# A change to a kernel

A Trainium2 kernel in raw Bass for eight cores. Each change is traced through the code before it is run; then its result is given, and at the end why.

## The inputs

From the reference program:

~~~python
D_MODEL = 2048
BATCH = 8
SEQ = 2048
DEPTH = 1
GRID_W = 64
Q_BLOCK = 128
A_HEADS = 8
A_HEAD_DIM = 64
A_V_DIM = 2 * A_HEAD_DIM
A_WIDTH = A_HEADS * A_V_DIM
B_HEADS = 8
B_KV_HEADS = 2
B_GROUP = B_HEADS // B_KV_HEADS
B_HEAD_DIM = 128
B_WIDTH = B_HEADS * B_HEAD_DIM
ROPE_SECTION = B_HEAD_DIM // 2
ROPE_THETA = 10000.0
N_BRANCHES = 2
IN_SIZES = (
    A_HEADS * 2 * A_HEAD_DIM,
    A_HEADS * 2 * A_HEAD_DIM,
    A_WIDTH,
    A_WIDTH,
    B_HEADS * B_HEAD_DIM,
    B_KV_HEADS * B_HEAD_DIM,
    B_KV_HEADS * B_HEAD_DIM,
    B_WIDTH,
    N_BRANCHES * D_MODEL,
)
IN_COLS = sum(IN_SIZES)
NORM_EPS = 1e-6
def setup_inputs(seed: int = 0) -> dict:
    key = jax.random.key(seed)
    ks = jax.random.split(key, 16)
    f32 = jnp.float32
    def gain(k, n):
        return (jnp.ones((DEPTH, n), f32) + 0.01 * jax.random.normal(k, (DEPTH, n), f32))
    return {
        "x": jax.random.normal(ks[0], (BATCH, SEQ, D_MODEL), f32),
        "norm_g": gain(ks[1], D_MODEL),
        "w_in": jax.random.normal(ks[2], (DEPTH, D_MODEL, IN_COLS), f32) * D_MODEL ** -0.5,
        "a_lambda_q1": 0.1 * jax.random.normal(ks[3], (DEPTH, A_HEAD_DIM), f32),
        "a_lambda_k1": 0.1 * jax.random.normal(ks[4], (DEPTH, A_HEAD_DIM), f32),
        "a_lambda_q2": 0.1 * jax.random.normal(ks[5], (DEPTH, A_HEAD_DIM), f32),
        "a_lambda_k2": 0.1 * jax.random.normal(ks[6], (DEPTH, A_HEAD_DIM), f32),
        "a_subln_g": gain(ks[7], A_V_DIM),
        "b_qnorm_g": gain(ks[8], B_HEAD_DIM),
        "b_knorm_g": gain(ks[9], B_HEAD_DIM),
        "w_proj_a": jax.random.normal(ks[10], (DEPTH, A_WIDTH, D_MODEL), f32) * A_WIDTH ** -0.5,
        "w_proj_b": jax.random.normal(ks[11], (DEPTH, B_WIDTH, D_MODEL), f32) * B_WIDTH ** -0.5,
        "w_out": jax.random.normal(ks[12], (DEPTH, D_MODEL, D_MODEL), f32) * D_MODEL ** -0.5,
        "final_g": jnp.ones((D_MODEL,), f32) + 0.01 * jax.random.normal(ks[13], (D_MODEL,), f32),
    }
~~~

## The kernel

This version passes the check below. Parts that the changes do not touch are left out, as marked.

~~~python
import math
from contextlib import ExitStack
import numpy as np
import concourse.bass as bass
import concourse.mybir as mybir
from concourse.bass_utils import run_bass_kernel_spmd
F32 = mybir.dt.float32
BF16 = mybir.dt.bfloat16
U8 = mybir.dt.uint8
AF = mybir.ActivationFunctionType
ALU = mybir.AluOpType
AX = mybir.AxisListType
S = 2048
D = 2048
KC = 16
NB = 16
BS = 512
TB = 4
HS = 1024
INC = 10752
OFF_AQ, OFF_AK, OFF_AV, OFF_AG = 0, 1024, 2048, 3072
OFF_BQ, OFF_BK, OFF_BV, OFF_BG, OFF_GM = 4096, 5120, 5376, 5632, 6656
EPS = 1e-6
GRID_W = 64
NROW = BS // GRID_W
LAM_INIT = 0.8 - 0.6 * math.exp(0.0)
NW = 5
NDELTA = (2 * S - 128 - 512) // 128 + 1
SCRB = 54784
SEMS = ("sm", "xt", "pj", "vt", "sc", "pv", "ep", "nr", "gt", "ot",
        "xb", "pa", "ex", "er", "nm", "sg", "rn",
        "ut", "pd", "vv", "st", "eo", "ro", "mg", "rs", "fo",
        "dc0", "dcid", "dx0", "dx1", "dabt", "dbm", "daug", "dqx", "dkx", "drope",
        "dwout", "dfg", "do0", "do1") + tuple(f"dw{i}" for i in range(NW))
class Counts:
    def __init__(self, sems, known):
        self.sems = sems
        self.total = {}
        self.value = {}
        self.known = known
    def up(self, name, key, by=1):
        self.total[name] = self.total.get(name, 0) + by
        self.value[(name, key)] = self.total[name]
        return self.sems[name], by
    def of(self, name, key):
        return self.sems[name], (self.known[(name, key)] if self.known else 1)
class Eng:
    def __init__(self, eng):
        self.eng = eng
        self.seen = {}
    def wait_ge(self, sem, value):
        if self.seen.get(id(sem), 0) < value:
            self.seen[id(sem)] = value
            self.eng.wait_ge(sem, value)
def weight_order():
    out = []
    for h in range(8):
        out += [("A", h, x) for x in "qkvg"]
    for gk in range(2):
        out += [("B", gk, "k"), ("B", gk, "v")]
        for hq in range(4):
            out += [("B", gk * 4 + hq, "q"), ("B", gk * 4 + hq, "g")]
    for half in range(2):
        for c in range(16):
            out += [("E", half, c, x) for x in "abyz"]
    return out
def program(nc, known):
    def din(name, shape):
        return nc.dram_tensor(name, list(shape), F32, kind="ExternalInput").ap()
    x_d = din("x", [S, D])
    win_d = din("w_in", [D, INC])
    wpa_d = din("w_proj_a", [1024, D])
    wpb_d = din("w_proj_b", [1024, D])
    wout_d = din("w_out", [D, D])
    pcol_d = din("pcol", [128, 19])
    lamv_d = din("lamv", [128, 256])
    fg_d = din("fgb", [128, D])
    cid_d = din("cident", [128, 384])
    cbias_d = din("cbias", [128, 2 * 896])
    abt_d = din("abt", [128, 8 * NDELTA])
    qaug_d = din("qaug", [128, S])
    kaug_d = din("kaug", [128, S])
    crope_d = din("crope", [128, 256])
    out_d = nc.dram_tensor("out", [S, D], F32, kind="ExternalOutput").ap()
    stack = ExitStack()
    sems = {n: stack.enter_context(nc.semaphore("s_" + n)) for n in SEMS}
    C = Counts(sems, known)
    up, of = C.up, C.of
    def sb(name, shape, dt):
        return nc.alloc_sbuf_tensor(name, list(shape), dt).ap()
    uT = sb("uT", [128, KC * S], BF16)
    uT3 = uT.rearrange("p (k s) -> p k s", k=KC)
    oag = sb("oag", [128, 8 * S], BF16)
    oag3 = oag.rearrange("p (k s) -> p k s", k=8)
    obg = sb("obg", [128, 8 * S], BF16)
    obg3 = obg.rearrange("p (k s) -> p k s", k=8)
    wsl = sb("wsl", [128, NW * KC * 128], BF16)
    wsl4 = wsl.rearrange("p (n k c) -> p n k c", n=NW, k=KC)
    CID = sb("cid", [128, 384], BF16)
    ident = CID[:, 0:128]
    ones = CID[:, 128:256]
    swapm = CID[:, 256:384]
    PCOL = sb("pcol_s", [128, 19], F32)
    LAMV = sb("lamv_s", [128, 256], F32)
    SMALL = sb("small", [128, 64], F32)
    SSQ = sb("ssq", [128, 4 * NB], F32)
    LPROD = sb("lprod", [128, 128], F32)
    SCR = sb("scr", [128, SCRB], U8)
    gcol = PCOL[:, 0:16]
    sub_col = PCOL[:, 16:17]
    gains = {"q": PCOL[:, 17:18], "k": PCOL[:, 18:19]}
    prod, ev, lam = SMALL[:, 0:2], SMALL[:, 2:4], SMALL[:, 4:5]
    neglam, sub08 = SMALL[:, 5:6], SMALL[:, 6:7]
    PSA = nc.alloc_psum_tensor("psA", [128, 2048], F32).ap()
    PSB = nc.alloc_psum_tensor("psB", [128, 2048], F32).ap()
    PS = [(PSA if j < 4 else PSB)[:, (j % 4) * 512:(j % 4 + 1) * 512] for j in range(8)]
    def ps_bf(j):
        return PS[j][:, 0:256].bitcast(BF16)
    def pair(b):
        return PSA[:, b * 512:(b + 2) * 512]
    place = [0]
    def carve(nbytes, dt):
        ap = SCR[:, place[0]:place[0] + nbytes]
        place[0] += (nbytes + 31) // 32 * 32
        assert place[0] <= SCRB
        return ap.bitcast(dt)
    xs = [carve(D * 4, F32) for _ in range(2)]
    xb = [carve(D * 2, BF16) for _ in range(2)]
    junk = carve(D * 2, BF16)
    place[0] = 0
    QX = [carve(S * 2, BF16) for _ in range(2)]
    KX = [carve(S * 2, BF16) for _ in range(2)]
    vvA = carve(S * 2, BF16)
    sgA = carve(S * 2, BF16)
    Bm = carve(2 * 896 * 2, BF16)
    ABT = carve(8 * NDELTA * 4, F32)
    PPA = [carve(2 * BS * 2, BF16) for _ in range(2)]
    off_T = place[0]
    T = [carve(BS * 4, F32) for _ in range(8)]
# ... lines 140 to 142 left out
    SQ = SCR[:, off_T:off_T + S * 2].bitcast(BF16)
    SK = SCR[:, off_T + 4096:off_T + 4096 + S * 2].bitcast(BF16)
# ... lines 145 to 151 left out
    ROPE = carve(256 * 4, F32)
    rope3 = ROPE.rearrange("p (a b) -> p a b", a=4)
    PPB = [carve(2 * BS * 2, BF16) for _ in range(2)]
# ... lines 155 to 158 left out
    rsB = [carve(BS * 4, F32) for _ in range(2)]
# ... lines 160 to 170 left out
    FG = wsl[:, 0:2 * D].bitcast(F32)
    JK = wsl[:, 2 * D:3 * D]
    worder = weight_order()
    wslot = {k: i % NW for i, k in enumerate(worder)}
    def wo(kc):
        return (oag3 if kc < 8 else obg3)[:, kc % 8, :]
    TILES = [(qb, kb) for qb in range(TB) for kb in range(NB)]
    heads_b = [(gk, gk * 4 + hq, hq == 0) for gk in range(2) for hq in range(4)]
    def tensor_program(eng):
        pe = Eng(eng)
        g = [0]
        freed = {}
        def bank():
            j = g[0] % 2
            g[0] += 1
            if j in freed:
                pe.wait_ge(*of(*freed[j]))
            return j
        def proj(name, sem, tb, freed_by):
            j = bank()
            pe.wait_ge(*of("dw%d" % wslot[name], name))
            pe.wait_ge(*of("ut", (tb * 4 + 3, 3)))
            for kc in range(KC):
                r = eng.matmul(PS[j][:, :], lhsT=wsl4[:, wslot[name], kc, :],
                               rhs=uT3[:, kc, tb * BS:(tb + 1) * BS], start=(kc == 0), stop=(kc == KC - 1))
            r.then_inc(*up(sem, (name, tb)))
            freed[j] = freed_by
            return j
        pe.wait_ge(*of("dcid", 0))
        for nb in range(NB):
            pe.wait_ge(*of("xb", nb))
            for g4 in range(4):
                j = bank()
                for i in range(4):
                    kc = g4 * 4 + i
                    r = eng.transpose(ps_bf(j)[:, i * 128:(i + 1) * 128], xb[nb % 2][:, kc * 128:(kc + 1) * 128], ident)
                r.then_inc(*up("xt", (nb, g4)))
                freed[j] = ("ut", (nb, g4))
        for h in range(8):
            if h:
                pe.wait_ge(*of("er", (h - 1, 3)))
            for x, sem in (("q", "pa"), ("k", "pd"), ("v", "pa")):
                for tb in range(TB):
                    proj(("A", h, x), "pj", tb, (sem, (("A", h, x), tb)))
            for tb in range(TB):
                j = bank()
                pe.wait_ge(*of("pa", (("A", h, "v"), tb)))
                for i in range(4):
                    t0 = tb * BS + i * 128
# ... lines 220 to 222 left out
            for tb in range(TB):
                proj(("A", h, "g"), "pj", tb, ("sg", (("A", h, "g"), tb)))
            pe.wait_ge(*of("dqx", h))
            pe.wait_ge(*of("dkx", h))
            pe.wait_ge(*of("dbm", 0))
            pe.wait_ge(*of("vv", ("A", h, TB - 1)))
            pe.wait_ge(*of("sg", (("A", h, "g"), TB - 1)))
            npair = [0]
            pair_user = {}
            def next_pair():
                p = npair[0] % 2
                npair[0] += 1
                if p in pair_user:
                    pe.wait_ge(*of(*pair_user[p]))
                return p, (2, 3) if p == 0 else (0, 1)
# ... lines 238 to 251 left out
            def pvsm(i, qb, kb):
                pe.wait_ge(*of("ex", ("A", h, i)))
                if kb == 0 and (h or qb):
                    pe.wait_ge(*of("eo", (h, qb - 1) if qb else (h - 1, 3)))
                    pe.wait_ge(*of("ep", (h, qb - 1) if qb else (h - 1, 3)))
                for m in range(2):
                    p_ap = PPA[i % 2][:, m * BS:(m + 1) * BS]
                    eng.matmul(PS[4 + m][:, :], lhsT=vvA[:, kb * 128:(kb + 1) * 128], rhs=p_ap,
                               start=(kb == 0), stop=(kb == NB - 1))
                    r = eng.matmul(PS[6 + m][:, :], lhsT=ones, rhs=p_ap, start=(kb == 0), stop=(kb == NB - 1))
                r.then_inc(*up("pv", ("A", h, i)))
            def epi2(qb):
                p, banks = next_pair()
                pe.wait_ge(*of("st", (h, qb)))
                eng.matmul(PS[banks[0]][:, :], lhsT=ones, rhs=sqA, start=True, stop=True).then_inc(*up("nr", ("A", h, qb)))
                pair_user[p] = ("er", (h, qb))
# ... lines 268 to 279 left out
            def normrope(name):
                for tb in range(TB):
                    proj(name, "pj", tb, ("rn", (name, tb)))
                    pe.wait_ge(*of("st", (name, tb)))
                    if (name, tb) != (("B", 0, "k"), 0):
                        pe.wait_ge(*of("ro", nr_before[0]))
                        pe.wait_ge(*of("rs", nr_before[0]))
                    if tb == 0 and h:
                        pe.wait_ge(*of("ex", ("B", h - 1, 31)))
                    eng.matmul(PS[2][:, :], lhsT=ones, rhs=sqB[tb % 2], start=True, stop=True)
                    eng.matmul(PS[3][:, :], lhsT=swapm, rhs=kp[tb % 2], start=True, stop=True).then_inc(*up("nr", (name, tb)))
                    nr_before[0] = (name, tb)
# ... lines 292 to 337 left out
        for half in range(2):
            for c in range(16):
                for tb in range(2):
# ... lines 341 to 345 left out
                    elif n == 0:
                        pe.wait_ge(*of("ex", ("B", 7, 31)))
                        pe.wait_ge(*of("eo", ("B", 7, 3)))
                    b0 = 4 * (n % 2)
# ... lines 350 to 376 left out
    def scalar_program(eng):
        act = Eng(eng)
        act.wait_ge(*of("sm", "prod"))
        eng.activation(out=ev, in_=prod, func=AF.Exp).then_inc(*up("er", "ev"))
        for nb in range(NB):
            ss, ln, rr = (SSQ[:, k * NB + nb:k * NB + nb + 1] for k in range(3))
            act.wait_ge(*of("dx%d" % (nb % 2), nb))
            if nb:
                act.wait_ge(*of("nm", (nb - 1, 0)))
            eng.activation(out=junk, in_=xs[nb % 2], func=AF.Square, accum_out=ss).then_inc(*up("nm", (nb, 0)))
            act.wait_ge(*of("nm", (nb, 0)))
            eng.activation(out=ln, in_=ss, func=AF.Ln, scale=1.0 / D, bias=EPS).then_inc(*up("nm", (nb, 1)))
            act.wait_ge(*of("nm", (nb, 1)))
            eng.activation(out=rr, in_=ln, func=AF.Exp, scale=-0.5).then_inc(*up("nm", (nb, 2)))
            act.wait_ge(*of("nm", (nb, 2)))
            if nb >= 2:
                act.wait_ge(*of("xt", (nb - 2, 3)))
            eng.activation(out=xb[nb % 2], in_=xs[nb % 2], func=AF.Copy, scale=rr).then_inc(*up("xb", nb))
        def silu(name, em, sgx):
            for tb in range(TB):
                j = em[tb % 2]
                act.wait_ge(*of("pj", (name, tb)))
                if tb >= 2:
                    act.wait_ge(*of("sg", (name, tb - 2)))
                eng.activation(out=j, in_=PS[bank_of[(name, tb)]][:, :], func=AF.Exp, scale=-1.0).then_inc(*up("nm", (name, tb, 0)))
                act.wait_ge(*of("nm", (name, tb, 0)))
                eng.activation(out=j, in_=j, func=AF.Ln, bias=1.0).then_inc(*up("nm", (name, tb, 1)))
                act.wait_ge(*of("nm", (name, tb, 1)))
                eng.activation(out=j, in_=j, func=AF.Exp, scale=-1.0).then_inc(*up("nm", (name, tb, 2)))
        act.wait_ge(*of("ut", (NB - 1, 3)))
        for h in range(8):
            if h:
                act.wait_ge(*of("dqx", h - 1))
                act.wait_ge(*of("ro", (h - 1, 3)))
            for tb in range(TB):
                act.wait_ge(*of("pj", (("A", h, "q"), tb)))
                eng.activation(out=SQ[:, tb * BS:(tb + 1) * BS], in_=PS[bank_of[(("A", h, "q"), tb)]][:, :], func=AF.Copy,
                               scale=float(2.0 ** (h - 2))).then_inc(*up("pa", (("A", h, "q"), tb)))
            for tb in range(TB):
                act.wait_ge(*of("pj", (("A", h, "v"), tb)))
                eng.activation(out=vTA[:, tb * BS:(tb + 1) * BS], in_=PS[bank_of[(("A", h, "v"), tb)]][:, :],
                               func=AF.Copy).then_inc(*up("pa", (("A", h, "v"), tb)))
            silu(("A", h, "g"), emA, sgA)
            act.wait_ge(*of("dabt", 0))
            def exps(i, qb, kb):
                delta = qb * BS - kb * 128
                acol = h * NDELTA + (delta + S - 128) // 128
                b0 = pair_of[("A", h, i)]
                act.wait_ge(*of("sc", ("A", h, i)))
                if i >= 2:
                    act.wait_ge(*of("pv", ("A", h, i - 2)))
                eng.activation(out=PPA[i % 2], in_=pair(b0), func=AF.Exp, scale=float(2.0 ** (-(h + 1))),
                               bias=ABT[:, acol:acol + 1]).then_inc(*up("ex", ("A", h, i)))
            def epi1(qb):
                act.wait_ge(*of("pv", ("A", h, qb * 16 + 15)))
                if qb:
                    act.wait_ge(*of("ro", (h, qb - 1)))
                act.wait_ge(*of("vt", ("A", h, TB - 1)))
                act.wait_ge(*of("dqx", h))
                for m, rr in ((0, r1A), (1, r2A)):
                    eng.activation(out=rr, in_=PS[6 + m][:, :], func=AF.Ln).then_inc(*up("ep", (h, qb) if m else (h, qb, 0)))
                    act.wait_ge(*of("ep", (h, qb) if m else (h, qb, 0)))
                    eng.activation(out=rr, in_=rr, func=AF.Exp, scale=-1.0).then_inc(*up("rs", (h, qb, m)))
            def epi2(qb):
                act.wait_ge(*of("nr", ("A", h, qb)))
                act.wait_ge(*of("vt", ("A", h, TB - 1)))
                eng.activation(out=rsA, in_=PS[pair_of[("An", h, qb)]][:, :], func=AF.Ln, scale=1.0 / 128,
                               bias=EPS).then_inc(*up("er", (h, qb)))
                act.wait_ge(*of("er", (h, qb)))
                eng.activation(out=rsA, in_=rsA, func=AF.Exp, scale=-0.5).then_inc(*up("rn", (h, qb)))
            for i, (qb, kb) in enumerate(TILES):
                exps(i, qb, kb)
# ... lines 449 to 455 left out
        for gk, h, first in heads_b:
            def normrope(name):
                for tb in range(TB):
                    act.wait_ge(*of("pj", (name, tb)))
                    if raw_before[tb % 2] is not None:
                        act.wait_ge(*of("st", raw_before[tb % 2]))
                    eng.activation(out=raw[tb % 2], in_=PS[bank_of[(name, tb)]][:, :], func=AF.Copy).then_inc(*up("rn", (name, tb)))
                    act.wait_ge(*of("nr", (name, tb)))
                    if raw_before[tb % 2] is not None:
                        act.wait_ge(*of("ro", raw_before[tb % 2]))
                    eng.activation(out=rsB[tb % 2], in_=PS[2][:, :], func=AF.Ln, scale=1.0 / 128, bias=EPS).then_inc(*up("rs", (name, tb)))
                    act.wait_ge(*of("rs", (name, tb)))
                    eng.activation(out=rsB[tb % 2], in_=rsB[tb % 2], func=AF.Exp, scale=-0.5).then_inc(*up("xb", (name, tb)))
                    raw_before[tb % 2] = (name, tb)
            if h == 0:
                raw_before = [None, None]
            if first:
                normrope(("B", gk, "k"))
                for tb in range(TB):
                    act.wait_ge(*of("pj", (("B", gk, "v"), tb)))
                    if gk:
                        act.wait_ge(*of("vt", ("B", gk - 1, tb)))
                    eng.activation(out=vTB[:, tb * BS:(tb + 1) * BS], in_=PS[bank_of[(("B", gk, "v"), tb)]][:, :],
                                   func=AF.Copy).then_inc(*up("pa", (("B", gk, "v"), tb)))
            normrope(("B", h, "q"))
            silu(("B", h, "g"), emB, sgB)
            for p in range(33):
                if p < 32:
# ... lines 484 to 486 left out
                    eng.activation(out=PPB[p % 2], in_=pair(2 if p % 2 == 0 else 0), func=AF.Exp,
                                   scale=128.0 ** -0.5).then_inc(*up("ex", ("B", h, p)))
                if p and p % 8 == 0:
                    qb = p // 8 - 1
                    act.wait_ge(*of("pv", ("B", h, p - 1)))
                    if h or qb:
                        act.wait_ge(*of("eo", ("B", h, qb - 1) if qb else ("B", h - 1, 3)))
                    eng.activation(out=r1B, in_=PS[6 + qb % 2][:, :], func=AF.Ln).then_inc(*up("ep", ("B", h, qb)))
                    act.wait_ge(*of("ep", ("B", h, qb)))
                    eng.activation(out=r1B, in_=r1B, func=AF.Exp, scale=-1.0).then_inc(*up("nm", ("B", h, qb)))
        act.wait_ge(*of("eo", ("B", 7, 3)))
        act.wait_ge(*of("pv", ("B", 7, 31)))
        for n in range(64):
# ... lines 500 to 503 left out
            act.wait_ge(*of("pj", (("E", half, c, "a"), tb)))
            eng.activation(out=sa[n % 2], in_=PS[b0][:, :], func=AF.Sigmoid).then_inc(*up("gt", (n, 0)))
            act.wait_ge(*of("pj", (("E", half, c, "b"), tb)))
            eng.activation(out=sbt[n % 2], in_=PS[b0 + 1][:, :], func=AF.Sigmoid).then_inc(*up("gt", n))
        act.wait_ge(*of("pj", (("E", 1, 15, "z"), 1)))
        for ts in range(NB):
            ss, ln, rr = (SSQ[:, k * NB + ts:k * NB + ts + 1] for k in (3, 1, 2))
            act.wait_ge(*of("fo", (ts, 3)))
            if ts:
                act.wait_ge(*of("nm", ("E", ts - 1, 0)))
            eng.activation(out=JK, in_=xh[ts % 2], func=AF.Square, accum_out=ss).then_inc(*up("nm", ("E", ts, 0)))
            act.wait_ge(*of("nm", ("E", ts, 0)))
            eng.activation(out=ln, in_=ss, func=AF.Ln, scale=1.0 / D, bias=EPS).then_inc(*up("nm", ("E", ts, 1)))
            act.wait_ge(*of("nm", ("E", ts, 1)))
            eng.activation(out=rr, in_=ln, func=AF.Exp, scale=-0.5).then_inc(*up("nm", ("E", ts, 2)))
    def vector_program(eng):
        dve = Eng(eng)
        dve.wait_ge(*of("dc0", 1))
        eng.tensor_tensor(out=LPROD[:, :], in0=LAMV[:, 0:128], in1=LAMV[:, 128:256], op=ALU.mult).then_inc(*up("sm", "lprod"))
        dve.wait_ge(*of("sm", "lprod"))
        eng.reduce_sum(out=prod, in_=LPROD.rearrange("p (a b) -> p a b", a=2), axis=AX.X).then_inc(*up("sm", "prod"))
        dve.wait_ge(*of("er", "ev"))
        eng.tensor_tensor(out=lam, in0=SMALL[:, 2:3], in1=SMALL[:, 3:4], op=ALU.subtract).then_inc(*up("sm", "lam"))
        dve.wait_ge(*of("sm", "lam"))
        eng.tensor_scalar(out=neglam, in0=lam, scalar1=LAM_INIT, scalar2=-1.0, op0=ALU.add, op1=ALU.mult).then_inc(*up("sm", "neglam"))
        eng.tensor_scalar(out=sub08, in0=sub_col, scalar1=1.0 - LAM_INIT, scalar2=None, op0=ALU.mult).then_inc(*up("sm", "sub08"))
        for nb in range(NB):
            for g4 in range(4):
                dve.wait_ge(*of("xt", (nb, g4)))
                eng.tensor_tensor(out=uT3[:, g4 * 4:(g4 + 1) * 4, nb * 128:(nb + 1) * 128],
                                  in0=ps_bf((nb * 4 + g4) % 2).rearrange("p (a b) -> p a b", a=4),
                                  in1=gcol[:, g4 * 4:(g4 + 1) * 4].unsqueeze(2).to_broadcast([128, 4, 128]),
                                  op=ALU.mult).then_inc(*up("ut", (nb, g4)))
        def silu(name, em, sgx):
            for tb in range(TB):
                dve.wait_ge(*of("nm", (name, tb, 2)))
                eng.tensor_tensor(out=sgx[:, tb * BS:(tb + 1) * BS], in0=PS[bank_of[(name, tb)]][:, :], in1=em[tb % 2],
                                  op=ALU.mult).then_inc(*up("sg", (name, tb)))
        dve.wait_ge(*of("sm", "sub08"))
        for h in range(8):
            if h:
                dve.wait_ge(*of("dkx", h - 1))
                dve.wait_ge(*of("ro", (h - 1, 3)))
            for tb in range(TB):
                dve.wait_ge(*of("pj", (("A", h, "k"), tb)))
                eng.tensor_copy(out=SK[:, tb * BS:(tb + 1) * BS],
                                in_=PS[bank_of[(("A", h, "k"), tb)]][:, :]).then_inc(*up("pd", (("A", h, "k"), tb)))
            for tb in range(TB):
                dve.wait_ge(*of("vt", ("A", h, tb)))
                eng.tensor_copy(out=vvA[:, tb * BS:(tb + 1) * BS], in_=ps_bf(bank_of[("A", h, tb)])).then_inc(*up("vv", ("A", h, tb)))
            silu(("A", h, "g"), emA, sgA)
            dve.wait_ge(*of("dkx", h))
            for qb in range(TB):
                dve.wait_ge(*of("pv", ("A", h, qb * 16 + 15)))
# ... lines 558 to 562 left out
                dve.wait_ge(*of("rs", (h, qb, 0)))
                eng.tensor_tensor(out=t1A, in0=t1A, in1=r1A, op=ALU.mult).then_inc(*up("fo", (h, qb, 1)))
                dve.wait_ge(*of("eo", (h, qb)))
                dve.wait_ge(*of("rs", (h, qb, 1)))
                eng.tensor_tensor(out=t2A, in0=t2A, in1=r2A, op=ALU.mult).then_inc(*up("fo", (h, qb, 2)))
                dve.wait_ge(*of("fo", (h, qb, 2)))
                eng.scalar_tensor_tensor(out=r1A, in0=t2A, scalar=neglam, in1=t1A, op0=ALU.mult,
                                         op1=ALU.add).then_inc(*up("fo", (h, qb, 3)))
                dve.wait_ge(*of("fo", (h, qb, 3)))
                eng.tensor_tensor(out=sqA, in0=r1A, in1=r1A, op=ALU.mult).then_inc(*up("st", (h, qb)))
                dve.wait_ge(*of("rn", (h, qb)))
                eng.tensor_tensor(out=t1A, in0=r1A, in1=rsA, op=ALU.mult).then_inc(*up("fo", (h, qb, 4)))
                dve.wait_ge(*of("fo", (h, qb, 4)))
                eng.scalar_tensor_tensor(out=oag3[:, h, qb * BS:(qb + 1) * BS], in0=t1A, scalar=sub08,
                                         in1=sgA[:, qb * BS:(qb + 1) * BS], op0=ALU.mult,
                                         op1=ALU.mult).then_inc(*up("ro", (h, qb)))
        dve.wait_ge(*of("ro", (7, 3)))
        dve.wait_ge(*of("drope", 0))
        for gk, h, first in heads_b:
            def normrope(name, dst):
                gain = gains[name[2]]
                for tb in range(TB):
                    s = tb % 2
                    dve.wait_ge(*of("rn", (name, tb)))
                    if nr_before[s] is not None:
                        dve.wait_ge(*of("nr", nr_before[s]))
                        dve.wait_ge(*of("ro", nr_before[s]))
                    eng.tensor_scalar(out=kp[s], in0=raw[s], scalar1=gain, scalar2=None, op0=ALU.mult).then_inc(*up("fo", (name, tb, 0)))
                    eng.tensor_tensor(out=sqB[s], in0=raw[s], in1=raw[s], op=ALU.mult).then_inc(*up("st", (name, tb)))
                    dve.wait_ge(*of("nr", (name, tb)))
                    dve.wait_ge(*of("fo", (name, tb, 0)))
# ... lines 594 to 596 left out
                    for half in range(2):
# ... lines 598 to 604 left out
                        eng.tensor_tensor(out=ra[ps_, :].rearrange("p (a b) -> p a b", b=64),
                                          in0=kp[s][ps_, :].rearrange("p (a b) -> p a b", b=64), in1=ct,
                                          op=ALU.mult).then_inc(*up("fo", (name, tb, 1 + 2 * half)))
                        eng.tensor_tensor(out=rb[ps_, :].rearrange("p (a b) -> p a b", b=64),
                                          in0=PS[3][ps_, :].rearrange("p (a b) -> p a b", b=64), in1=st,
                                          op=ALU.mult).then_inc(*up("fo", (name, tb, 2 + 2 * half)))
                    dve.wait_ge(*of("fo", (name, tb, 4)))
                    eng.tensor_tensor(out=ra, in0=ra, in1=rb, op=ALU.add).then_inc(*up("fo", (name, tb, 5)))
                    dve.wait_ge(*of("fo", (name, tb, 5)))
                    dve.wait_ge(*of("xb", (name, tb)))
                    eng.tensor_tensor(out=dst[:, tb * BS:(tb + 1) * BS], in0=ra, in1=rsB[s],
                                      op=ALU.mult).then_inc(*up("ro", (name, tb)))
                    nr_before[s] = (name, tb)
            if h == 0:
                nr_before = [None, None]
            if h:
                dve.wait_ge(*of("sc", ("B", h - 1, 31)))
            if first:
                normrope(("B", gk, "k"), kT)
                for tb in range(TB):
                    dve.wait_ge(*of("vt", ("B", gk, tb)))
                    eng.tensor_copy(out=vvB[:, tb * BS:(tb + 1) * BS], in_=ps_bf(bank_of[("B", gk, tb)])).then_inc(*up("vv", ("B", gk, tb)))
            normrope(("B", h, "q"), qT)
            silu(("B", h, "g"), emB, sgB)
            for qb in range(TB):
                dve.wait_ge(*of("pv", ("B", h, qb * 8 + 7)))
                dve.wait_ge(*of("nm", ("B", h, qb)))
                if h or qb:
                    dve.wait_ge(*of("eo", ("B", h, qb - 1) if qb else ("B", h - 1, 3)))
                eng.tensor_tensor(out=t1B, in0=PS[4 + qb % 2][:, :], in1=r1B, op=ALU.mult).then_inc(*up("fo", ("B", h, qb)))
                dve.wait_ge(*of("fo", ("B", h, qb)))
                eng.tensor_tensor(out=obg3[:, h, qb * BS:(qb + 1) * BS], in0=t1B, in1=sgB[:, qb * BS:(qb + 1) * BS],
                                  op=ALU.mult).then_inc(*up("eo", ("B", h, qb)))
        for n in range(64):
            half, c, tb = n // 32, n // 2 % 16, n % 2
            b0 = 4 * (n % 2)
            dve.wait_ge(*of("gt", n))
            dve.wait_ge(*of("pj", (("E", half, c, "y"), tb)))
            eng.tensor_tensor(out=sa[n % 2], in0=PS[b0 + 2][:, :], in1=sa[n % 2], op=ALU.mult).then_inc(*up("fo", ("E", n, 0)))
            dve.wait_ge(*of("pj", (("E", half, c, "z"), tb)))
            eng.tensor_tensor(out=sbt[n % 2], in0=PS[b0 + 3][:, :], in1=sbt[n % 2], op=ALU.mult).then_inc(*up("fo", ("E", n, 1)))
            dve.wait_ge(*of("fo", ("E", n, 1)))
            dst = (mT0 if half == 0 else uT3)[:, c, tb * BS:(tb + 1) * BS]
            eng.tensor_tensor(out=dst, in0=sa[n % 2], in1=sbt[n % 2], op=ALU.add).then_inc(*up("mg", n))
        dve.wait_ge(*of("dfg", 0))
        for ts in range(NB):
            t = xh[ts % 2]
            dve.wait_ge(*of("dx%d" % (ts % 2), ("E", ts)))
            for q in range(4):
                dve.wait_ge(*of("ot", (ts, q)))
                eng.tensor_tensor(out=t[:, q * 512:(q + 1) * 512], in0=PS[4 * (ts % 2) + q][:, :], in1=t[:, q * 512:(q + 1) * 512],
                                  op=ALU.add).then_inc(*up("fo", (ts, q)))
            dve.wait_ge(*of("fo", (ts, 3)))
            dve.wait_ge(*of("nm", ("E", ts, 2)))
            eng.scalar_tensor_tensor(out=t, in0=t, scalar=SSQ[:, 2 * NB + ts:2 * NB + ts + 1], in1=FG, op0=ALU.mult,
                                     op1=ALU.mult).then_inc(*up("rs", ("E", ts)))
    def gpsimd_program(eng):
        pool = Eng(eng)
        eng.dma_start(out=CID[:, :], in_=cid_d[:, :]).then_inc(*up("dcid", 0, 16))
        def weights(i):
            name = worder[i]
            slot = i % NW
            if i >= NW:
                before = worder[i - NW]
                pool.wait_ge(*of("pj", (before, 1 if before[0] == "E" else TB - 1)))
            if name[0] == "E":
                c = name[2]
                col = {"a": OFF_GM, "b": OFF_GM + D, "y": 0, "z": 0}[name[3]] + c * 128
                src = {"a": win_d, "b": win_d, "y": wpa_d, "z": wpb_d}[name[3]][:, col:col + 128]
            else:
                col = {("A", "q"): OFF_AQ, ("A", "k"): OFF_AK, ("A", "v"): OFF_AV, ("A", "g"): OFF_AG,
                       ("B", "q"): OFF_BQ, ("B", "k"): OFF_BK, ("B", "v"): OFF_BV, ("B", "g"): OFF_BG}[(name[0], name[2])]
                col += name[1] * 128
                src = win_d[:, col:col + 128]
            kcn = 8 if name[0] == "E" and name[3] in "yz" else KC
            eng.dma_start(out=wsl4[:, slot, 0:kcn, :],
                          in_=src.rearrange("(k p) c -> p k c", p=128)).then_inc(*up("dw%d" % slot, name, 16))
        for i in range(NW):
            weights(i)
        pool.wait_ge(*of("ut", (NB - 1, 3)))
        pool.wait_ge(*of("xb", NB - 1))
        eng.dma_start(out=Bm, in_=cbias_d[:, :]).then_inc(*up("dbm", 0, 16))
        for m in range(2):
            eng.dma_start(out=QX[m], in_=qaug_d[:, :]).then_inc(*up("daug", ("q", m), 16))
            eng.dma_start(out=KX[m], in_=kaug_d[:, :]).then_inc(*up("daug", ("k", m), 16))
        for i in range(NW, len(worder)):
            weights(i)
        pool.wait_ge(*of("pj", (("E", 1, 15, "z"), 1)))
        for kc in range(KC):
            eng.dma_start(out=wo(kc), in_=wout_d[kc * 128:(kc + 1) * 128, :]).then_inc(*up("dwout", 0, 16))
    def sync_program(eng):
        sp = Eng(eng)
        eng.dma_start(out=PCOL[:, :], in_=pcol_d[:, :]).then_inc(*up("dc0", 0, 16))
        eng.dma_start(out=LAMV[:, :], in_=lamv_d[:, :]).then_inc(*up("dc0", 1, 16))
        for nb in range(NB):
            if nb >= 2:
                sp.wait_ge(*of("xb", nb - 2))
            eng.dma_start(out=xs[nb % 2], in_=x_d[nb * 128:(nb + 1) * 128, :]).then_inc(*up("dx%d" % (nb % 2), nb, 16))
        sp.wait_ge(*of("xb", NB - 1))
        sp.wait_ge(*of("xt", (NB - 1, 3)))
        eng.dma_start(out=ABT, in_=abt_d[:, :]).then_inc(*up("dabt", 0, 16))
        sp.wait_ge(*of("daug", ("k", 1)))
        for h in range(8):
            sp.wait_ge(*of("pa", (("A", h, "q"), TB - 1)))
            if h:
                sp.wait_ge(*of("sc", ("A", h - 1, 63)))
            eng.dma_start(out=QX[0][0:64, :], in_=SQ[0:64, :]).then_inc(*up("dqx", (h, 0), 16))
            eng.dma_start(out=QX[1][0:64, :], in_=SQ[64:128, :]).then_inc(*up("dqx", h, 16))
            sp.wait_ge(*of("pd", (("A", h, "k"), TB - 1)))
            eng.dma_start(out=KX[0][0:64, :], in_=SK[0:64, :]).then_inc(*up("dkx", (h, 0), 16))
            eng.dma_start(out=KX[1][0:64, :], in_=SK[64:128, :]).then_inc(*up("dkx", h, 16))
        sp.wait_ge(*of("ro", (7, 3)))
        sp.wait_ge(*of("nr", ("A", 7, 3)))
        eng.dma_start(out=ROPE, in_=crope_d[:, :]).then_inc(*up("drope", 0, 16))
        sp.wait_ge(*of("pj", (("E", 1, 15, "z"), 1)))
        eng.dma_start(out=FG, in_=fg_d[:, :]).then_inc(*up("dfg", 0, 16))
        sp.wait_ge(*of("mg", 63))
        for ts in range(NB):
            if ts >= 2:
                sp.wait_ge(*of("do%d" % (ts % 2), ts - 2))
            eng.dma_start(out=xh[ts % 2], in_=x_d[ts * 128:(ts + 1) * 128, :]).then_inc(*up("dx%d" % (ts % 2), ("E", ts), 16))
            if ts:
                sp.wait_ge(*of("rs", ("E", ts - 1)))
                eng.dma_start(out=out_d[(ts - 1) * 128:ts * 128, :], in_=xh[(ts - 1) % 2]).then_inc(*up("do%d" % ((ts - 1) % 2), ts - 1, 16))
        sp.wait_ge(*of("rs", ("E", 15)))
        eng.dma_start(out=out_d[15 * 128:16 * 128, :], in_=xh[1]).then_inc(*up("do1", 15, 16))
        sp.wait_ge(*of("do0", 14))
        sp.wait_ge(*of("do1", 15))
    bank_of, pair_of = {}, {}
    n = NB * 4
    for h in range(8):
        for x in "qkvtg":
            for tb in range(TB):
                bank_of[("A", h, tb) if x == "t" else (("A", h, x), tb)] = n % 2
                n += 1
        k = 0
        for i in range(64):
            pair_of[("A", h, i)] = 2 if k % 2 == 0 else 0
            k += 1
# ... lines 744 to 761 left out
def build_nc(s):
    assert s == S
    known = program(bass.Bass("TRN2", target_bir_lowering=False), None)
    nc = bass.Bass("TRN2", target_bir_lowering=False)
    program(nc, known)
    return nc
def make_consts(S):
    p = np.arange(128, dtype=np.float64)[:, None]
    ident = np.eye(128, dtype=np.float32)
    ones = np.ones((128, 128), np.float32)
    swap = np.zeros((128, 128), np.float32)
    for i in range(128):
        sec, r = divmod(i, 64)
        partner = sec * 64 + (r + 32) % 64
        swap[i, partner] = 1.0
    cident = np.concatenate([ident, ones, swap], axis=1).astype(np.float32)
    j = np.arange(512, dtype=np.float64)[None, :]
    B0 = (j - p)
    c = np.arange(896, dtype=np.float64)[None, :]
    Bm = np.abs(c - p - 384.0)
    Bhi = 256.0 * np.floor(Bm / 256.0)
    cbias = np.concatenate([-Bhi, -(Bm - Bhi)], axis=1).astype(np.float32)
    n = 32
    inv = (10000.0 ** (-np.arange(0, 64, 2, dtype=np.float32) / 64.0)).astype(np.float32)
    d = np.arange(64)
    invd = inv[d % 32]
    sign = np.where(d < 32, -1.0, 1.0).astype(np.float32)
    rows = np.arange(32, dtype=np.float32)
    cols = np.arange(64, dtype=np.float32)
    ang_r = (rows[None, :] * invd[:, None]).astype(np.float32)
    ang_c = (cols[None, :] * invd[:, None]).astype(np.float32)
    crope = np.zeros((128, 4, 64), np.float32)
    crope[0:64, 0, 0:32] = np.cos(ang_r)
    crope[0:64, 1, 0:32] = np.sin(ang_r) * sign[:, None]
    crope[64:128, 2, :] = np.cos(ang_c)
    crope[64:128, 3, :] = np.sin(ang_c) * sign[:, None]
    nd = (2 * S - 128 - 512) // 128 + 1
    abt = np.zeros((128, 8 * nd), np.float32)
    for h in range(8):
        slope = 2.0 ** (-(h + 1))
        for di in range(nd):
            delta = di * 128 - (S - 128)
            pp = np.arange(128, dtype=np.float64)
            if delta >= 128:
                abt[:, h * nd + di] = slope * (pp - delta)
            elif delta <= -512:
                abt[:, h * nd + di] = slope * (delta - pp)
    t = np.arange(S)
    jl = t % 512
    ja = (256 * (jl // 256)).astype(np.float32)
    jb = (jl % 256).astype(np.float32)
    qaug = np.zeros((128, S), np.float32)
    qaug[64], qaug[65] = ja, jb
    qaug[96], qaug[97] = -2.0 * ja, -2.0 * jb
    kaug = np.zeros((128, S), np.float32)
    kaug[64] = kaug[65] = kaug[96] = kaug[97] = 1.0
    return cident, cbias, crope.reshape(128, 256), abt, qaug, kaug
def make_in_maps(x, norm_g, w_in, a_lambda_q1, a_lambda_k1, a_lambda_q2, a_lambda_k2, a_subln_g, b_qnorm_g,
                 b_knorm_g, w_proj_a, w_proj_b, w_out, final_g, S):
    f = lambda a: np.ascontiguousarray(np.asarray(a, dtype=np.float32))
    cident, cbias, crope, abt, qaug, kaug = make_consts(S)
    pcol = np.zeros((128, 19), np.float32)
    pcol[:, 0:16] = f(norm_g).reshape(16, 128).T
    pcol[:, 16] = f(a_subln_g).reshape(128)
    pcol[:, 17] = f(b_qnorm_g).reshape(128)
    pcol[:, 18] = f(b_knorm_g).reshape(128)
    lamrow = np.concatenate([f(a_lambda_q1).reshape(64), f(a_lambda_q2).reshape(64),
                             f(a_lambda_k1).reshape(64), f(a_lambda_k2).reshape(64)])
    lamv = np.ascontiguousarray(np.broadcast_to(lamrow[None, :], (128, 256)))
    fgb = np.ascontiguousarray(np.broadcast_to(f(final_g).reshape(1, D), (128, D)))
    shared = {
        "w_in": f(w_in).reshape(D, INC), "w_proj_a": f(w_proj_a).reshape(1024, D),
        "w_proj_b": f(w_proj_b).reshape(1024, D), "w_out": f(w_out).reshape(D, D),
        "pcol": pcol, "lamv": lamv, "fgb": fgb, "cident": cident, "cbias": cbias, "crope": crope, "abt": abt, "qaug": qaug, "kaug": kaug,
    }
    xx = f(x)
    maps = []
    for b in range(xx.shape[0]):
        m = dict(shared)
        m["x"] = np.ascontiguousarray(xx[b])
        maps.append(m)
    return maps
_NC_CACHE = {}
def kernel(x, norm_g, w_in, a_lambda_q1, a_lambda_k1, a_lambda_q2, a_lambda_k2, a_subln_g, b_qnorm_g,
           b_knorm_g, w_proj_a, w_proj_b, w_out, final_g):
    x = np.asarray(x)
    B, S, _ = x.shape
    if S not in _NC_CACHE:
        _NC_CACHE[S] = build_nc(S)
    nc = _NC_CACHE[S]
    maps = make_in_maps(x, norm_g, w_in, a_lambda_q1, a_lambda_k1, a_lambda_q2, a_lambda_k2, a_subln_g,
                        b_qnorm_g, b_knorm_g, w_proj_a, w_proj_b, w_out, final_g, S)
    res = run_bass_kernel_spmd(nc, maps, core_ids=list(range(B)))
    out = np.stack([np.asarray(r["out"], dtype=np.float32) for r in res.results], axis=0)
    return out
~~~

## The check

Each version is built for the chip and then run in the instruction-level simulator with its race detector on. The run must end, and the outputs must be finite and agree with the reference within bounds. A version can fail by a data race, a semaphore race, a deadlock, NaN or inf, wrong values, a read of memory that it has not written, or a refusal by the build. The simulator fills memory that was never written with NaN and refuses most reads of bytes that still belong to an earlier tile.

## Change 1, to the kernel above

~~~diff
--- before.py
+++ after.py
@@ -28,9 +28,9 @@
 NDELTA = (2 * S - 128 - 512) // 128 + 1
 SCRB = 54784
 SEMS = ("sm", "xt", "pj", "vt", "sc", "pv", "ep", "nr", "gt", "ot",
-        "xb", "pa", "ex", "er", "nm", "sg", "rn",
+        "xb", "xr", "pa", "ex", "er", "nm", "sg", "rn",
         "ut", "pd", "vv", "st", "eo", "ro", "mg", "rs", "fo",
-        "dc0", "dcid", "dx0", "dx1", "dabt", "dbm", "daug", "dqx", "dkx", "drope",
+        "dc0", "dcid", "dng", "dt0", "dt1", "dx0", "dx1", "dabt", "dbm", "daug", "dqx", "dkx", "drope",
         "dwout", "dfg", "do0", "do1") + tuple(f"dw{i}" for i in range(NW))
 class Counts:
     def __init__(self, sems, known):
@@ -72,9 +72,10 @@
     wpa_d = din("w_proj_a", [1024, D])
     wpb_d = din("w_proj_b", [1024, D])
     wout_d = din("w_out", [D, D])
-    pcol_d = din("pcol", [128, 19])
+    pcol_d = din("pcol", [128, 3])
     lamv_d = din("lamv", [128, 256])
     fg_d = din("fgb", [128, D])
+    ng_d = din("ngb", [128, D])
     cid_d = din("cident", [128, 384])
     cbias_d = din("cbias", [128, 2 * 896])
     abt_d = din("abt", [128, 8 * NDELTA])
@@ -100,15 +101,14 @@
     ident = CID[:, 0:128]
     ones = CID[:, 128:256]
     swapm = CID[:, 256:384]
-    PCOL = sb("pcol_s", [128, 19], F32)
+    PCOL = sb("pcol_s", [128, 3], F32)
     LAMV = sb("lamv_s", [128, 256], F32)
     SMALL = sb("small", [128, 64], F32)
     SSQ = sb("ssq", [128, 4 * NB], F32)
     LPROD = sb("lprod", [128, 128], F32)
     SCR = sb("scr", [128, SCRB], U8)
-    gcol = PCOL[:, 0:16]
-    sub_col = PCOL[:, 16:17]
-    gains = {"q": PCOL[:, 17:18], "k": PCOL[:, 18:19]}
+    sub_col = PCOL[:, 0:1]
+    gains = {"q": PCOL[:, 1:2], "k": PCOL[:, 2:3]}
     prod, ev, lam = SMALL[:, 0:2], SMALL[:, 2:4], SMALL[:, 4:5]
     neglam, sub08 = SMALL[:, 5:6], SMALL[:, 6:7]
     PSA = nc.alloc_psum_tensor("psA", [128, 2048], F32).ap()
@@ -127,6 +127,7 @@
     xs = [carve(D * 4, F32) for _ in range(2)]
     xb = [carve(D * 2, BF16) for _ in range(2)]
     junk = carve(D * 2, BF16)
+    NG = carve(D * 4, F32)
     place[0] = 0
     QX = [carve(S * 2, BF16) for _ in range(2)]
     KX = [carve(S * 2, BF16) for _ in range(2)]
@@ -189,7 +190,8 @@
         def proj(name, sem, tb, freed_by):
             j = bank()
             pe.wait_ge(*of("dw%d" % wslot[name], name))
-            pe.wait_ge(*of("ut", (tb * 4 + 3, 3)))
+            pe.wait_ge(*of("dt0", tb * 4 + 2))
+            pe.wait_ge(*of("dt1", tb * 4 + 3))
             for kc in range(KC):
                 r = eng.matmul(PS[j][:, :], lhsT=wsl4[:, wslot[name], kc, :],
                                rhs=uT3[:, kc, tb * BS:(tb + 1) * BS], start=(kc == 0), stop=(kc == KC - 1))
@@ -197,15 +199,6 @@
             freed[j] = freed_by
             return j
         pe.wait_ge(*of("dcid", 0))
-        for nb in range(NB):
-            pe.wait_ge(*of("xb", nb))
-            for g4 in range(4):
-                j = bank()
-                for i in range(4):
-                    kc = g4 * 4 + i
-                    r = eng.transpose(ps_bf(j)[:, i * 128:(i + 1) * 128], xb[nb % 2][:, kc * 128:(kc + 1) * 128], ident)
-                r.then_inc(*up("xt", (nb, g4)))
-                freed[j] = ("ut", (nb, g4))
         for h in range(8):
             if h:
                 pe.wait_ge(*of("er", (h - 1, 3)))
@@ -388,10 +381,6 @@
             eng.activation(out=ln, in_=ss, func=AF.Ln, scale=1.0 / D, bias=EPS).then_inc(*up("nm", (nb, 1)))
             act.wait_ge(*of("nm", (nb, 1)))
             eng.activation(out=rr, in_=ln, func=AF.Exp, scale=-0.5).then_inc(*up("nm", (nb, 2)))
-            act.wait_ge(*of("nm", (nb, 2)))
-            if nb >= 2:
-                act.wait_ge(*of("xt", (nb - 2, 3)))
-            eng.activation(out=xb[nb % 2], in_=xs[nb % 2], func=AF.Copy, scale=rr).then_inc(*up("xb", nb))
         def silu(name, em, sgx):
             for tb in range(TB):
                 j = em[tb % 2]
@@ -403,7 +392,9 @@
                 eng.activation(out=j, in_=j, func=AF.Ln, bias=1.0).then_inc(*up("nm", (name, tb, 1)))
                 act.wait_ge(*of("nm", (name, tb, 1)))
                 eng.activation(out=j, in_=j, func=AF.Exp, scale=-1.0).then_inc(*up("nm", (name, tb, 2)))
-        act.wait_ge(*of("ut", (NB - 1, 3)))
+        act.wait_ge(*of("xb", NB - 1))
+        act.wait_ge(*of("dt0", NB - 2))
+        act.wait_ge(*of("dt1", NB - 1))
         for h in range(8):
             if h:
                 act.wait_ge(*of("dqx", h - 1))
@@ -465,7 +456,7 @@
                         act.wait_ge(*of("ro", raw_before[tb % 2]))
                     eng.activation(out=rsB[tb % 2], in_=PS[2][:, :], func=AF.Ln, scale=1.0 / 128, bias=EPS).then_inc(*up("rs", (name, tb)))
                     act.wait_ge(*of("rs", (name, tb)))
-                    eng.activation(out=rsB[tb % 2], in_=rsB[tb % 2], func=AF.Exp, scale=-0.5).then_inc(*up("xb", (name, tb)))
+                    eng.activation(out=rsB[tb % 2], in_=rsB[tb % 2], func=AF.Exp, scale=-0.5).then_inc(*up("xr", (name, tb)))
                     raw_before[tb % 2] = (name, tb)
             if h == 0:
                 raw_before = [None, None]
@@ -527,19 +518,22 @@
         dve.wait_ge(*of("sm", "lam"))
         eng.tensor_scalar(out=neglam, in0=lam, scalar1=LAM_INIT, scalar2=-1.0, op0=ALU.add, op1=ALU.mult).then_inc(*up("sm", "neglam"))
         eng.tensor_scalar(out=sub08, in0=sub_col, scalar1=1.0 - LAM_INIT, scalar2=None, op0=ALU.mult).then_inc(*up("sm", "sub08"))
+        dve.wait_ge(*of("dng", 0))
         for nb in range(NB):
-            for g4 in range(4):
-                dve.wait_ge(*of("xt", (nb, g4)))
-                eng.tensor_tensor(out=uT3[:, g4 * 4:(g4 + 1) * 4, nb * 128:(nb + 1) * 128],
-                                  in0=ps_bf((nb * 4 + g4) % 2).rearrange("p (a b) -> p a b", a=4),
-                                  in1=gcol[:, g4 * 4:(g4 + 1) * 4].unsqueeze(2).to_broadcast([128, 4, 128]),
-                                  op=ALU.mult).then_inc(*up("ut", (nb, g4)))
+            dve.wait_ge(*of("dx%d" % (nb % 2), nb))
+            dve.wait_ge(*of("nm", (nb, 2)))
+            if nb >= 2:
+                dve.wait_ge(*of("dt%d" % (nb % 2), nb - 2))
+            eng.scalar_tensor_tensor(out=xb[nb % 2], in0=xs[nb % 2], scalar=SSQ[:, 2 * NB + nb:2 * NB + nb + 1], in1=NG,
+                                     op0=ALU.mult, op1=ALU.mult).then_inc(*up("xb", nb))
         def silu(name, em, sgx):
             for tb in range(TB):
                 dve.wait_ge(*of("nm", (name, tb, 2)))
                 eng.tensor_tensor(out=sgx[:, tb * BS:(tb + 1) * BS], in0=PS[bank_of[(name, tb)]][:, :], in1=em[tb % 2],
                                   op=ALU.mult).then_inc(*up("sg", (name, tb)))
         dve.wait_ge(*of("sm", "sub08"))
+        dve.wait_ge(*of("dt0", NB - 2))
+        dve.wait_ge(*of("dt1", NB - 1))
         for h in range(8):
             if h:
                 dve.wait_ge(*of("dkx", h - 1))
@@ -611,7 +605,7 @@
                     dve.wait_ge(*of("fo", (name, tb, 4)))
                     eng.tensor_tensor(out=ra, in0=ra, in1=rb, op=ALU.add).then_inc(*up("fo", (name, tb, 5)))
                     dve.wait_ge(*of("fo", (name, tb, 5)))
-                    dve.wait_ge(*of("xb", (name, tb)))
+                    dve.wait_ge(*of("xr", (name, tb)))
                     eng.tensor_tensor(out=dst[:, tb * BS:(tb + 1) * BS], in0=ra, in1=rsB[s],
                                       op=ALU.mult).then_inc(*up("ro", (name, tb)))
                     nr_before[s] = (name, tb)
@@ -681,8 +675,9 @@
                           in_=src.rearrange("(k p) c -> p k c", p=128)).then_inc(*up("dw%d" % slot, name, 16))
         for i in range(NW):
             weights(i)
-        pool.wait_ge(*of("ut", (NB - 1, 3)))
         pool.wait_ge(*of("xb", NB - 1))
+        pool.wait_ge(*of("dt0", NB - 2))
+        pool.wait_ge(*of("dt1", NB - 1))
         eng.dma_start(out=Bm, in_=cbias_d[:, :]).then_inc(*up("dbm", 0, 16))
         for m in range(2):
             eng.dma_start(out=QX[m], in_=qaug_d[:, :]).then_inc(*up("daug", ("q", m), 16))
@@ -696,12 +691,16 @@
         sp = Eng(eng)
         eng.dma_start(out=PCOL[:, :], in_=pcol_d[:, :]).then_inc(*up("dc0", 0, 16))
         eng.dma_start(out=LAMV[:, :], in_=lamv_d[:, :]).then_inc(*up("dc0", 1, 16))
+        for nb in range(2):
+            eng.dma_start(out=xs[nb], in_=x_d[nb * 128:(nb + 1) * 128, :]).then_inc(*up("dx%d" % nb, nb, 16))
+        eng.dma_start(out=NG, in_=ng_d[:, :]).then_inc(*up("dng", 0, 16))
         for nb in range(NB):
-            if nb >= 2:
-                sp.wait_ge(*of("xb", nb - 2))
-            eng.dma_start(out=xs[nb % 2], in_=x_d[nb * 128:(nb + 1) * 128, :]).then_inc(*up("dx%d" % (nb % 2), nb, 16))
-        sp.wait_ge(*of("xb", NB - 1))
-        sp.wait_ge(*of("xt", (NB - 1, 3)))
+            sp.wait_ge(*of("xb", nb))
+            eng.dma_start_transpose(out=uT3[:, :, nb * 128:(nb + 1) * 128], in_=xb[nb % 2]).then_inc(*up("dt%d" % (nb % 2), nb, 16))
+            if nb + 2 < NB:
+                eng.dma_start(out=xs[nb % 2], in_=x_d[(nb + 2) * 128:(nb + 3) * 128, :]).then_inc(*up("dx%d" % (nb % 2), nb + 2, 16))
+        sp.wait_ge(*of("dt0", NB - 2))
+        sp.wait_ge(*of("dt1", NB - 1))
         eng.dma_start(out=ABT, in_=abt_d[:, :]).then_inc(*up("dabt", 0, 16))
         sp.wait_ge(*of("daug", ("k", 1)))
         for h in range(8):
@@ -731,7 +730,7 @@
         sp.wait_ge(*of("do0", 14))
         sp.wait_ge(*of("do1", 15))
     bank_of, pair_of = {}, {}
-    n = NB * 4
+    n = 0
     for h in range(8):
         for x in "qkvtg":
             for tb in range(TB):
@@ -820,19 +819,16 @@
                  b_knorm_g, w_proj_a, w_proj_b, w_out, final_g, S):
     f = lambda a: np.ascontiguousarray(np.asarray(a, dtype=np.float32))
     cident, cbias, crope, abt, qaug, kaug = make_consts(S)
-    pcol = np.zeros((128, 19), np.float32)
-    pcol[:, 0:16] = f(norm_g).reshape(16, 128).T
-    pcol[:, 16] = f(a_subln_g).reshape(128)
-    pcol[:, 17] = f(b_qnorm_g).reshape(128)
-    pcol[:, 18] = f(b_knorm_g).reshape(128)
+    pcol = np.stack([f(a_subln_g).reshape(128), f(b_qnorm_g).reshape(128), f(b_knorm_g).reshape(128)], axis=1)
     lamrow = np.concatenate([f(a_lambda_q1).reshape(64), f(a_lambda_q2).reshape(64),
                              f(a_lambda_k1).reshape(64), f(a_lambda_k2).reshape(64)])
     lamv = np.ascontiguousarray(np.broadcast_to(lamrow[None, :], (128, 256)))
+    ngb = np.ascontiguousarray(np.broadcast_to(f(norm_g).reshape(1, D), (128, D)))
     fgb = np.ascontiguousarray(np.broadcast_to(f(final_g).reshape(1, D), (128, D)))
     shared = {
         "w_in": f(w_in).reshape(D, INC), "w_proj_a": f(w_proj_a).reshape(1024, D),
         "w_proj_b": f(w_proj_b).reshape(1024, D), "w_out": f(w_out).reshape(D, D),
-        "pcol": pcol, "lamv": lamv, "fgb": fgb, "cident": cident, "cbias": cbias, "crope": crope, "abt": abt, "qaug": qaug, "kaug": kaug,
+        "pcol": pcol, "lamv": lamv, "fgb": fgb, "ngb": ngb, "cident": cident, "cbias": cbias, "crope": crope, "abt": abt, "qaug": qaug, "kaug": kaug,
     }
     xx = f(x)
     maps = []
~~~

### Trace

1. The diff, in order.
- SEMS gains `xr`, `dng`, `dt0`, `dt1`.
- `pcol` shrinks from 19 columns to 3. A new input `ngb` [128, D] is declared. `gcol` goes, and the sub/q/k gains move to columns 0, 1 and 2.
- `NG` (8192 bytes) is carved after `junk` in SCR.
- `proj` waits on `dt0`/`dt1` instead of `ut`. The PE transposes of xb are removed.
- ScalarE loses the xb copy and its `nm(nb,2)` and `xt` waits. It gains `xb`/`dt` waits before the heads.
- Branch B's `xb` counts become `xr` on both sides.
- VectorE writes xb by `scalar_tensor_tensor` and waits for `dt` before the heads.
- The Pool gate changes from `ut` plus `xb` to `xb` plus `dt`.
- SP preloads x0, x1 and NG, then transposes each xb into uT by DMA.
- The `bank_of` count starts at 0.
- The host builds `ngb` and a 3-column `pcol`.

2. Names and host data. `np.stack(..., axis=1)` of three [128] vectors gives [128, 3], in the order subln, q, k. The slices 0:1, 1:2 and 2:3 match it. `ngb` is norm_g broadcast over partitions, indexed by feature along the free axis, and xb has tokens on partitions, so the gain lands on the right feature. The old `gcol` applied the same gain after the transpose. The product x·rr·g is now rounded to bf16 once.

3. Does NG fit, and whom does it overlay? xs takes 0..16384, xb 16384..24576, junk 24576..28672 and NG 28672..36864. That is well below 54784. In the second layout QX/KX fill 0..16384, vvA 16384..20480, sgA ..24576, Bm ..28160. NDELTA = 3456//128+1 = 28, so ABT is 896 bytes and ends at 29056. PPA ends at 33152, and SQ is 33152..37248, with SK after it. NG therefore lies under part of ABT, all of PPA and most of SQ. The later writers must follow the last NG read, which is xb 15.

4. Gates for those overlays. ScalarE writes SQ after `act.wait_ge(*of("xb", NB - 1))`. SP loads ABT after its loop has waited for xb 15. PPA comes later on ScalarE. Bm, QX and KX are loaded by Pool after xb 15 and both `dt` waits. junk's last reader or writer is Square 15, ahead of `nm(15,2)`, which VectorE waits for before xb 15. vvA over xb[0] and sgA over xb[1] are VectorE writes, and it now waits `dt0, NB - 2` and `dt1, NB - 1`, so the DMA reads of xb have ended.

5. First trips of the pipeline. SP issues x0 (dx0=16), x1 (dx1=16) and NG (dng=16), then waits xb 0. ScalarE runs Square, Ln, Exp for nb=0, bringing nm to 3. VectorE waits dx0≥16, nm≥3 and dng, and multiplies xs[0] by SSQ column 32 and NG. The loop `k * NB + nb` puts rr at k=2, hence column 32+nb, as read. All operands are SBUF starting at partition 0, so the different-quadrant hazard does not arise. SP then transposes xb[0] and loads x2 into xs[0]. Is ScalarE finished with xs[0]? xb 0 follows nm(0,2), which follows Square 0 by the nm waits. Closed.

6. A middle trip, nb=6. VectorE waits dt0 for nb=4, whose value is 48 (transposes 0, 2, 4). It then overwrites xb[0]. SP waits xb 6 before transpose 6 and before x8. The last trip, nb=15, waits dt1 for 13 (112), and transpose 15 brings dt1 to 128. `nb + 2 < NB` stops loads after 13+2=15, so each dx semaphore has eight increments before phase E adds its own.

7. Can DMA completions mix on one semaphore? The Trainium skill's DMA page warns that two DMAs in flight on one semaphore can satisfy a count early. Transpose 8 on dt0 is issued after xb 8, which waited for transpose 6 in full, so dt0 has one DMA in flight. dx0's load of nb+2 follows xb nb, which waited load nb. NG has its own semaphore. Thus `dt0, tb*4+2` = 32 at tb=0 really means transposes 0 and 2, and dt1 = 32 means 1 and 3.

8. Counted waits on nm without the `nm(nb,2)` wait on ScalarE: Exp nb and Square nb+1 may be adjacent. Value 3nb+3 could matter if Square finished first, but ScalarE is strict FIFO by the Trainium skill's tensor-engine and PSUM pages. Square nb+1 reads xs and writes junk and a different SSQ column, so no data edge is lost.

9. Why `xr`? Previously ScalarE owned every `xb` increment. With VectorE now incrementing it, branch B's ScalarE increments would mix engines on one counter. Both uses, the Exp and VectorE's wait, are renamed to `xr`. The remaining `xb` waits use integer keys with one VectorE producer.

10. Is the transpose legal and correctly laid out? Input xb is [128 tokens, 2048] bf16, output is [128, 16, 128], and the intended result is out[p,k,s] = in[s, 128k+p], equal to the old per-kc PE transposes. The Trainium skill's DMA page allows HWDGE, a 2-byte type, SBUF destination, partition count a multiple of 16 and 32-byte alignment: SP issues it, and the column step is nb·256 bytes. How the builder's method orders the 3-D output is not shown, so the blocked reading is an assumption. Two transposes in flight are both on SP, one stream, and other DMAs are plain ones.

11. PE side. The first projection uses bank 0 with no `freed`. `n = 0` matches g=0; the removed 64 uses were even, so parity was unaffected anyway. PE may start tb=0 while transposes for tokens 512 and up land. Those are other columns of uT, and each `proj` waits its own four blocks. `ident` is still used for v transposes after `dcid`.

12. Cycles? ScalarE needs dx and its own nm; VectorE needs dx, dng, nm and dt nb-2; SP needs xb nb, which needs of SP only earlier loads and transposes. PE's third projection waits `pa`, and ScalarE reaches it after dt 15, which does not depend on PE. Pool's first five weights wait for nothing. No cycle.

13. Left-out lines (partly left out: scores, epilogues, E) might name `ut` or `xt`; the printed lines show no remaining wait on either. Phase E reuses SSQ after ScalarE's xb 15 wait, so VectorE's reads there have ended.

14. No fault was found. The riskiest access is the transposing DMA's write of uT read by `proj`, closed by `pe.wait_ge(*of("dt1", tb * 4 + 3))` with its dt0 partner. The residual risk is the builder's or detector's handling of the 3-D transpose. The forecast is a pass.

Verdict before the run: it passes the check (chance of passing: 80 in 100).

### Result

The version passed the check. It also gave the right result on a Trainium2 chip.

## Why change 1 passed

A near version deadlocked:

~~~text
DeadlockException: Deadlock detected!
simulate(): machine quiescent with 5 timeline(s) still parked — deadlock:
  Core 0: ACT waits for SP, SP waits for ACT.
  Core 0: ACT is stuck at I-14502 (EventSemaphore, just before kernel.py:379): s_dx0 (Sem131) is 16 and must be >= 32. SP I-21433 (DMACopy, kernel.py:701) would add 16, but comes 2 instructions after I-21431, where SP is stuck; 14 more instructions would add to it.
  Core 0: SP is stuck at I-21431 (EventSemaphore, just before kernel.py:699): s_xb (Sem110) is 2 and must be >= 41. ACT I-16827 (Activation, kernel.py:459) would add 1, but comes 2325 instructions after I-14502, where ACT is stuck; 53 more instructions would add to it.
[cut]
~~~

From that version to this one:

~~~diff
--- before.py
+++ after.py
@@ -29,5 +29,5 @@
 SCRB = 54784
 SEMS = ("sm", "xt", "pj", "vt", "sc", "pv", "ep", "nr", "gt", "ot",
-        "xb", "pa", "ex", "er", "nm", "sg", "rn",
+        "xb", "xr", "pa", "ex", "er", "nm", "sg", "rn",
         "ut", "pd", "vv", "st", "eo", "ro", "mg", "rs", "fo",
         "dc0", "dcid", "dng", "dt0", "dt1", "dx0", "dx1", "dabt", "dbm", "daug", "dqx", "dkx", "drope",
@@ -457,5 +457,5 @@
                     eng.activation(out=rsB[tb % 2], in_=PS[2][:, :], func=AF.Ln, scale=1.0 / 128, bias=EPS).then_inc(*up("rs", (name, tb)))
                     act.wait_ge(*of("rs", (name, tb)))
-                    eng.activation(out=rsB[tb % 2], in_=rsB[tb % 2], func=AF.Exp, scale=-0.5).then_inc(*up("xb", (name, tb)))
+                    eng.activation(out=rsB[tb % 2], in_=rsB[tb % 2], func=AF.Exp, scale=-0.5).then_inc(*up("xr", (name, tb)))
                     raw_before[tb % 2] = (name, tb)
             if h == 0:
@@ -606,5 +606,5 @@
                     eng.tensor_tensor(out=ra, in0=ra, in1=rb, op=ALU.add).then_inc(*up("fo", (name, tb, 5)))
                     dve.wait_ge(*of("fo", (name, tb, 5)))
-                    dve.wait_ge(*of("xb", (name, tb)))
+                    dve.wait_ge(*of("xr", (name, tb)))
                     eng.tensor_tensor(out=dst[:, tb * BS:(tb + 1) * BS], in0=ra, in1=rsB[s],
                                       op=ALU.mult).then_inc(*up("ro", (name, tb)))
~~~

The fragile place is the `xb` count. VectorE now writes `xb` and increments it, while branch B's ScalarE rsB step used to increment the same name. `Counts.up` gives each key the running total in the order the engine programs are traced, not in run order. Before the change ScalarE produced every `xb` count in run order: 16 blocks, then branch B.

Renaming branch B's `up("xb", (name, tb))` and its VectorE wait to `xr` leaves one producer, so `("xb", 0)` is 1.

The near version kept `xb` there. Branch B has 2 k and 8 q names of 4 blocks, 40 increments. With `scalar_program` traced before `vector_program`, block 0 becomes 41, which is the message's `must be >= 41`. The calls in that order are not printed; the 41 shows it. VectorE had delivered blocks 0 and 1, so `s_xb` is 2. SP stops before loading x2, ScalarE waits for `s_dx0` at 32, and branch B's 40 counts, without which VectorE's 16 cannot reach 41, lie behind ScalarE's own stall. The named instruction plus 53 more is 54, and 56 in all less 2 agrees.

The deciding rule comes from the code (`Counts`), and the message confirms it. The reuse of xb's bytes and the reads of uT are held by the full `dt0`/`dt1` waits.

The trace in hindsight. The forecast was right. Step 9 touched the deciding line: it noted that branch B's ScalarE increments "would mix engines on one counter" and that the rename leaves one VectorE producer. It did not say what mixing does: trace order would make block 0's value 41, a certain deadlock. Step 12's cycle search likewise used the names without those values. The overlay sums (NG 28672..36864, SQ from 33152) and the counts 48, 112 and 128 recompute. Step 10 rested on a guess about the 3-D transpose layout; the simulator and chip results settle it. Step 13 rested on left-out lines; the passing run closes that doubt for this version.

To carry over. When a change moves a semaphore's producer to another engine and wait values are totals taken in tracing order, list every remaining increment of that name and recompute the first wait's value in that order.
